# A change to a kernel

A Trainium2 kernel in raw Bass. Each change is traced through the code before it is run; then its result is given, and at the end why.

## The inputs

From the reference program:

~~~python
D_MODEL = 1024
BATCH = 1
SEQ = 2048
DEPTH = 2
DEC_BATCH = 1
DEC_SEQ = 32
PAST_LEN = 2048
CHUNK = 64
Q_BLOCK = 128
HEAD_DIM = 64
D_MIX = D_MODEL
A_WIDTH = D_MIX // 2
A_HEADS = A_WIDTH // HEAD_DIM
A_KV_HEADS = A_HEADS // 4
A_GROUP = A_HEADS // A_KV_HEADS
IDX_HEADS = A_HEADS
IDX_DIM = HEAD_DIM
IDX_W_SCALE = (IDX_HEADS * IDX_DIM) ** -0.5
TOPK_MAX = 256
B_WIDTH = D_MIX // 4
B_HEADS = B_WIDTH // HEAD_DIM
C_WIDTH = D_MIX // 4
C_HEADS = C_WIDTH // HEAD_DIM
ROPE_THETA = 10000.0
EPS = 1e-6
_SIZES = (A_WIDTH, A_KV_HEADS * HEAD_DIM, A_KV_HEADS * HEAD_DIM, A_WIDTH,
          IDX_HEADS * IDX_DIM, IDX_DIM, IDX_HEADS,
          B_WIDTH, B_WIDTH, B_WIDTH, B_WIDTH,
          C_WIDTH, C_WIDTH, C_WIDTH, C_WIDTH)
SPLIT_IDX = tuple(int(s) for s in np.cumsum(_SIZES)[:-1])
N_IN = int(sum(_SIZES))
kernel_name = 'hymba_dsa_hgrn2_retention_stream_step'
_drawn_inputs = setup_inputs
def setup_inputs(seed: int = 0) -> dict:
    key = jax.random.key(seed)
    ks = jax.random.split(key, 16)
    nrm = jax.random.normal
    f32 = jnp.float32
    return {
        'x_prompt': nrm(ks[0], (BATCH, SEQ, D_MODEL), f32),
        'x_sample': nrm(ks[1], (DEC_BATCH, DEC_SEQ, D_MODEL), f32),
        'cache_k': nrm(ks[2], (DEPTH, DEC_BATCH, PAST_LEN, A_KV_HEADS, HEAD_DIM), f32),
        'cache_v': nrm(ks[3], (DEPTH, DEC_BATCH, PAST_LEN, A_KV_HEADS, HEAD_DIM), f32),
        'cache_idx_k': nrm(ks[4], (DEPTH, DEC_BATCH, PAST_LEN, IDX_DIM), f32),
        'state_hgrn': 0.5 * nrm(ks[5], (DEPTH, DEC_BATCH, B_HEADS, HEAD_DIM, HEAD_DIM), f32),
        'state_ret': 4.0 * nrm(ks[6], (DEPTH, DEC_BATCH, C_HEADS, HEAD_DIM, HEAD_DIM), f32),
        'norm_g': 1.0 + 0.02 * nrm(ks[7], (DEPTH, D_MODEL), f32),
        'w_in': nrm(ks[8], (DEPTH, D_MODEL, N_IN), f32) * (D_MODEL ** -0.5),
        'q_norm_g': 1.0 + 0.02 * nrm(ks[9], (DEPTH, HEAD_DIM), f32),
        'k_norm_g': 1.0 + 0.02 * nrm(ks[10], (DEPTH, HEAD_DIM), f32),
        'hgrn_lb_logits': 0.5 * nrm(ks[11], (DEPTH, B_WIDTH), f32),
        'hgrn_norm_g': 1.0 + 0.02 * nrm(ks[12], (DEPTH, HEAD_DIM), f32),
        'ret_norm_g': 1.0 + 0.02 * nrm(ks[13], (DEPTH, HEAD_DIM), f32),
        'w_out': nrm(ks[14], (DEPTH, D_MIX, D_MODEL), f32) * (D_MIX ** -0.5),
    }
def setup_inputs(seed=0):
    import zlib
    import numpy as np
    out = dict(_drawn_inputs(seed))
    spreads = {}
    factors = {'q_norm_g': 27.395, 'hgrn_norm_g': 7.044, 'ret_norm_g': 6.365}
    for name, (base, spread) in spreads.items():
        noise = np.random.default_rng([zlib.crc32(name.encode()), seed]).standard_normal(out[name].shape)
        drawn = base * np.exp(spread * noise) if base else spread * noise
        out[name] = __import__('jax').numpy.asarray(drawn.astype(out[name].dtype))
    for name, factor in factors.items():
        out[name] = (out[name] * factor).astype(out[name].dtype)
    return out
~~~

## The kernel

This version passes the check below. Parts that the changes do not touch are left out, as marked.

~~~python
from contextlib import ExitStack
import numpy as np
import concourse.bass as bass
from concourse import mybir
F32 = mybir.dt.float32
BF16 = mybir.dt.bfloat16
I32 = mybir.dt.int32
ALU = mybir.AluOpType
ACT = mybir.ActivationFunctionType
AX_X = mybir.AxisListType.X
P = 128
HD = 64
# ... lines 13 to 18 left out
WIN = 32
# ... lines 20 to 22 left out
GROUPS = [("bqf", 512), ("big", 512), ("cqk", 512), ("cvg", 512), ("iq", 512), ("kvi", 328), ("aq", 512), ("ag", 512)]
GI = {n: i for i, (n, _) in enumerate(GROUPS)}
GOFF = {n: sum(w for _, w in GROUPS[:i]) for i, (n, _) in enumerate(GROUPS)}
N_IN = sum(w for _, w in GROUPS)
NG = len(GROUPS)
PJ_BANKS = 4
# ... lines 29 to 31 left out
class Steps:
    def __init__(self, eng, sem, base=0):
        self.eng, self.sem, self.base, self.n = eng, sem, base, 0
    def __call__(self, ins):
        self.n += 1
        ins.then_inc(self.sem, 1)
        self.eng.wait_ge(self.sem, self.base + self.n)
# ... lines 39 to 53 stand in the diff
        return nc.dram_tensor(name, shape, F32, kind="Internal").ap()
    kT_d, ikT_d = scratch("kT_d", [P, SEQ + TS]), scratch("ikT_d", [P, SEQ + TS])
    qT_d, iqT_d = scratch("qT_d", [NBLK, P, 4 * P]), scratch("iqT_d", [NBLK, P, 4 * P])
    iw_d, y_d = scratch("iw_d", [NBLK, P, 8]), scratch("y_d", [NBLK, P, D])
    def rows(b):
        return (b * P, P) if b < NB else (SEQ, TS)
    def recurrent_half(l, sem):
# ... lines 61 to 67 stand in the diff
            lrow = sb("lrow", [P, 2, P])
            ksc = sb("ksc", [P, 2, 4])
            gt = sb("gt", [P, 2, 2])
            bmask = sb("bmask", [P, P])
            ng = sb("ng", [P, DC])
            qg, kg = sb("qg", [P, HD]), sb("kg", [P, HD])
            hg, rg = sb("hg", [P, HD]), sb("rg", [P, HD])
            x = sb("x", [P, D])
            hT = sb("hT", [P, DC, P])
            bqf = sb("bqf", [P, 4, P])
            bi, egb, gb = sb("bi", [P, 256]), sb("egb", [P, 256]), sb("gb", [P, 256])
            cv, egc, gc = sb("cv", [P, 256]), sb("egc", [P, 256]), sb("gc", [P, 256])
# ... lines 80 to 102 left out
            sqa, junk = sb("sqa", [P, 512]), sb("junk", [P, D], BF16)
            def ps(name):
                return ctx.enter_context(nc.psum_tensor(name, [P, 512], F32))
            PJ = [ps(f"PJ{i}") for i in range(PJ_BANKS)]
            TR = [ps("TR0"), ps("TR1")]
            ATT, OU = ps("ATT"), ps("OU")
            trv = [t[:].rearrange("p (c t) -> p c t", c=4) for t in TR]
            consts, states_in, x_in = sem("consts"), sem("states_in"), sem("x_in")
            w_in_s = [sem(f"w_{n}") for n, _ in GROUPS]
# ... lines 112 to 135 left out
            def _(sp):
                def load_x(b):
                    r0, T = rows(b)
                    sp.dma_start(x[0:T, :], xs[l, r0:r0 + T, :]).then_inc(x_in, 16)
                load_x(0)
                for d, s in ((rope[:], c_rope[:, :, :]), (causal[:], c_causal[:, :]), (dmat[:], c_dmat[:, :, :]),
                             (lrow[:], c_lrow[:, :, :]), (ksc[:], c_ksc[:, :, :]), (gt[:], c_gt[:, :, :]),
                             (bmask[:], c_bmask[:, :]), (ng[:], norm_g[l, :, :]),
# ... lines 144 to 151 stand in the diff
                    o0 = r0 if b < NB else 0
                    if b == NB:
                        sp.wait_ge(sh_ok, 2 * NB)
                        for j in range(4):
                            sp.dma_start(hg_p[l, j, :, :], S2[64 * (j % 2):64 * (j % 2) + 64, j // 2, 64 * (j % 2):64 * (j % 2) + 64]).then_inc(st_st, 16)
                            sp.dma_start(rt_p[l, j, :, :], R2[64 * (j % 2):64 * (j % 2) + 64, j // 2, 64 * (j % 2):64 * (j % 2) + 64]).then_inc(st_st, 16)
# ... lines 158 to 161 left out
                    if b < NB:
# ... lines 163 to 195 left out
            def _(pe):
                mm = nc.tensor.matmul
                def transposes(dst, src, T):
                    for c, s in enumerate(src):
                        last = nc.tensor.transpose(dst[:, c, 0:T], s, ident[0:T, 0:T])
                    return last
                def x_transposes(t):
                    pe.wait_ge(h_ok, t + 1)
                    for half in range(2):
# ... lines 205 to 209 left out
                        for c in range(4):
                            k = 4 * half + c
                            last = nc.tensor.transpose(trv[bank][:, c, :], x[:, k * P:(k + 1) * P], ident[:])
                        last.then_inc(xT_ok, 1)
                def project(t, T, n):
                    g = GI[n]
                    wd = GROUPS[g][1]
                    if not isinstance(t, int) or t > 0 or g >= PJ_BANKS:
                        pn = GROUPS[(g - PJ_BANKS) % NG][0]
                        tt = t if g >= PJ_BANKS else t - 1
                        if pn in ACT_G:
                            pe.wait_ge(act_read, tt * len(ACT_G) + ACT_G[pn])
                        if pn in DVE_G:
# ... lines 223 to 230 stand in the diff
                    pe.wait_ge(hT_ok, 2 * t + 2)
                    project(t, T, "bqf")
                    project(t, T, "big")
                    pe.wait_ge(act_read, t * len(ACT_G) + ACT_G["bqf"])
                    wait(pe, hT_ok, 2 * t + 2)
# ... lines 236 to 244 left out
                    for p in range(2):
                        last = nc.tensor.transpose(TR[0][0:T, p * P:(p + 1) * P], k2T[:, p, 0:T], ident[:])
                    last.then_inc(k2t_ok, 1)
                    for h in (0, 2, 1, 3):
                        p, r = h // 2, slice(64 * (h % 2), 64 * (h % 2) + 64)
                        if h == 1:
                            last.then_inc(even_heads, 1)
                            pe.wait_ge(even_heads, 2 * t + 1)
                        for i in reversed(range(T // WIN)):
                            m = (WIN, 2 * WIN, P, P)[i]
                            q = qe if i == 0 else qw
                            last = mm(ATT[0:m, h * P + i * WIN:h * P + (i + 1) * WIN], kt[r, p, i, 0:m],
                                      q[r, p, i * WIN:(i + 1) * WIN], start=True, stop=True)
                    last.then_inc(atth_ok, 1)
# ... lines 259 to 262 left out
                    if isinstance(t, int) and t == NB:
# ... lines 264 to 268 left out
                    for h in (0, 2, 1, 3):
                        p, r = h // 2, slice(64 * (h % 2), 64 * (h % 2) + 64)
                        if h == 1:
                            last.then_inc(even_heads, 1)
                            pe.wait_ge(even_heads, 2 * t + 2)
                        last = mm(ATT[0:T, h * P:h * P + T], cqkT[r, 2 + p, 0:T], cqkT[r, p, 0:T], start=True, stop=True)
                    last.then_inc(attr_ok, 1)
# ... lines 276 to 280 left out
                    recurrence(T, cqs, R2, attr, cv, cks, or_ok)
                    project(t, T, "aq")
                    pe.wait_ge(ki_ok, t + 1)
                    for c, s in enumerate((ak, ik2)):
                        last = nc.tensor.transpose(trv[0][:, c, 0:T], s[0:T, :], ident[0:T, 0:T])
                    last.then_inc(kiT_ok, 1)
# ... lines 287 to 295 left out
                def recurrence(T, q, state, att, v, kend, done):
                    for p in range(2):
                        mm(OU[0:T, p * P:(p + 1) * P], q[:, p, 0:T], state[:, p, :], start=(p == 0), stop=False)
                    for h in range(4):
                        mm(OU[0:T, h * HD:(h + 1) * HD], att[0:T, h, 0:T], v[0:T, h * HD:(h + 1) * HD],
                           start=False, stop=(h == 3))
                    for p in range(2):
                        ke = kend[0:T, p, :] if len(kend.shape) == 3 else kend[0:T, p * P:(p + 1) * P]
                        last = mm(OU[:, 256 + p * P:256 + (p + 1) * P], ke, v[0:T, p * P:(p + 1) * P], start=True, stop=True)
                    last.then_inc(done, 1)
# ... lines 306 to 308 left out
                if NB > 1:
                    with pe.Fori(1, NB) as t:
                        block_of(t, P)
                block_of(NB, TS)
            @block.scalar
            def _(act):
                A = nc.scalar.activation
                def front(t, T):
                    act.wait_ge(x_in, 16 * t + 16)
                    A(junk[0:T, :], x[0:T, :], ACT.Square, accum_out=ssx[0:T, :]).then_inc(x_sq, 1)
                    act.wait_ge(x_rs, t + 1)
                    A(x[0:T, :], x[0:T, :], ACT.Copy, scale=rsx[0:T, 0:1]).then_inc(h_ok, 1)
                def read_proj(t, n):
                    act.wait_ge(proj, t * NG + GI[n] + 1)
                def block_of(t, T):
                    pj = {n: PJ[GI[n] % PJ_BANKS] for n in GI}
                    read_proj(t, "bqf")
                    wait(act, bqfT_ok, t)
                    A(bqf[0:T, :, :], pj["bqf"][0:T, :].rearrange("p (c n) -> p c n", c=4), ACT.Copy).then_inc(act_read, 1)
                    read_proj(t, "big")
                    wait(act, oh_ok, t)
                    A(bi[0:T, :], pj["big"][0:T, 0:256], ACT.Copy)
                    wait(act, yb_ok, 2 * t)
                    A(egb[0:T, :], pj["big"][0:T, 256:512], ACT.Exp, scale=-1.0).then_inc(act_read, 1)
                    act.wait_ge(bqfT_ok, t + 1)
                    A(ef[:, :, 0:T], trv[0][:, 2:4, 0:T], ACT.Exp, scale=-1.0).then_inc(ef_ok, 1)
                    A(bqT[:, :, 0:T], trv[0][:, 0:2, 0:T], ACT.Copy).then_inc(bq_copied, 1)
                    act.wait_ge(f_ok, t + 1)
                    A(fT[:, :, 0:T], fT[:, :, 0:T], ACT.Ln).then_inc(lf_ok, 1)
# ... lines 338 to 340 left out
                    A(qe[:, :, 0:T], bT[:, :, 0:T], ACT.Exp).then_inc(eb_ok, 1)
                    if T > WIN:
                        A(qw[:, :, WIN:T], bw[:, :, WIN:T], ACT.Exp).then_inc(eb_ok, 1)
                    else:
                        A(qw[:, :, 0:T], bT[:, :, 0:T], ACT.Exp).then_inc(eb_ok, 1)
                    for p in range(2):
                        A(k2T[:, p, 0:T], bT[:, p, 0:T], ACT.Exp, scale=-1.0, bias=bT[:, p, T - 1:T])
                        for i in range(T // WIN):
                            ref = 0.0 if i == 0 else bT[:, p, i * WIN - 1:i * WIN]
                            A(kt[:, p, i, 0:(i + 1) * WIN], bT[:, p, 0:(i + 1) * WIN], ACT.Exp, scale=-1.0, bias=ref)
                    A(elast[:], bT[:, :, T - 1], ACT.Exp).then_inc(kt_ok, 1)
                    read_proj(t, "cvg")
                    wait(act, or_ok, t)
                    A(cv[0:T, :], pj["cvg"][0:T, 0:256], ACT.Copy)
                    wait(act, yb_ok, 2 * t)
                    A(egc[0:T, :], pj["cvg"][0:T, 256:512], ACT.Exp, scale=-1.0).then_inc(act_read, 1)
                    act.wait_ge(cqkT_ok, t + 1)
                    wait(act, attr_ok, t)
                    A(cqkT[:, :, 0:T], trv[1][:, :, 0:T], ACT.Copy).then_inc(cqkT_c, 1)
                    act.wait_ge(k2t_ok, t + 1)
                    A(k2[0:T, :, :], TR[0][0:T, 0:256].rearrange("p (c n) -> p c n", c=2), ACT.Copy).then_inc(k2_ok, 1)
                    act.wait_ge(oh_ok, t + 1)
                    wait(act, msoh, 2 * t)
                    A(sqo[0:T, :], OU[0:T, 0:256], ACT.Square).then_inc(sqo_ok, 1)
# ... lines 365 to 367 left out
                    A(av[0:T, :], kvi[0:T, 128:256], ACT.Copy)
                    A(iw[0:T, :], kvi[0:T, 320:328], ACT.Copy, scale=IDX_W_SCALE).then_inc(av_ok, 1)
                    wait(act, msk, t)
                    A(sqk[0:T, :], kvi[0:T, 0:128], ACT.Square).then_inc(sqk_ok, 1)
                    act.wait_ge(iqT_ok, t + 1)
                    wait(act, st_iq, 16 * t)
                    A(iqT[:, :, 0:T], trv[1][:, :, 0:T], ACT.Copy).then_inc(iqT_c, 1)
                    act.wait_ge(or_ok, t + 1)
                    act.wait_ge(msoh, 2 * t + 1)
                    A(sqo[0:T, :], OU[0:T, 0:256], ACT.Square).then_inc(sqo_ok, 1)
# ... lines 378 to 380 left out
                    A(sqa[0:T, :], pj["aq"][0:T, :], ACT.Square).then_inc(act_read, 1)
# ... lines 382 to 385 left out
                    A(kiT[:, :, 0:T], trv[0][:, 0:2, 0:T], ACT.Copy).then_inc(kiT_c, 1)
                    read_proj(t, "ag")
                    wait(act, dve_read, t * len(DVE_G))
                    A(ega[0:T, :], pj["ag"][0:T, :], ACT.Exp, scale=-1.0).then_inc(act_read, 1)
                    act.wait_ge(aqT_ok, t + 1)
                    wait(act, st_q, 16 * t)
                    A(qT[:, :, 0:T], trv[1][:, :, 0:T], ACT.Copy).then_inc(aqT_c, 1)
# ... lines 393 to 397 left out
                if NB > 1:
                    with act.Fori(1, NB) as t:
                        block_of(t, P)
                block_of(NB, TS)
            @block.gpsimd
            def _(pool):
                def rsqrt(src_ok, done, out, in_, value):
                    pool.wait_ge(src_ok, value)
                    nc.gpsimd.tensor_tensor(out, in_, mhalf[0:in_.shape[0], 0:in_.shape[1]], ALU.pow).then_inc(done, 1)
# ... lines 407 to 416 left out
                if NB > 1:
                    with pool.Fori(1, NB) as t:
                        block_of(t, P)
                block_of(NB, TS)
            @block.vector
            def _(dve):
                V = nc.vector
                def bc(ap, shape, axis):
                    return ap.unsqueeze(axis).broadcast_to(shape)
# ... lines 426 to 428 left out
                def rotate(step, t, T, src, dst, nh, read=(), done=()):
# ... lines 430 to 432 left out
                    d4 = dst.rearrange("p (h g d) -> p h g d", g=2, d=HALF)
# ... lines 434 to 454 left out
                def block_of(t, T):
                    base = t * DVE_STEPS if isinstance(t, int) else dve.snap(t * DVE_STEPS)
                    n = [0]
                    def step(ins, done=None, value=None):
                        if done is not None:
                            ins.then_inc(done, 1)
# ... lines 461 to 463 left out
                        ins.then_inc(dve_step, 1)
# ... lines 465 to 469 left out
                    pj = {g: PJ[GI[g] % PJ_BANKS] for g in GI}
# ... lines 471 to 487 left out
                    step(V.tensor_tensor(gb3, gb3, bc(hg[0:T, :], h3, 1), ALU.mult))
# ... lines 489 to 518 left out
                    step(V.tensor_tensor(gc3, gc3, bc(rg[0:T, :], h3, 1), ALU.mult))
# ... lines 520 to 523 left out
                    for i in range(nw):
                        m = (i + 1) * WIN
                        tw = slice(i * WIN, m)
# ... lines 527 to 556 left out
                    step(V.tensor_tensor(k3, k3, bc(kg[0:T, :], [T, 2, HD], 1), ALU.mult))
# ... lines 558 to 566 left out
                    step(V.tensor_tensor(a3, a3, bc(qg[0:T, :], [T, 8, HD], 1), ALU.mult))
# ... lines 568 to 579 left out
                def x_mean_square(t):
                    dve.wait_ge(x_sq, t + 1)
                    V.tensor_scalar(ssx[:], ssx[:], 1.0 / D, EPS, ALU.mult, ALU.add).then_inc(x_ms, 1)
                def x_to_hT(t):
                    for half in range(2):
                        dve.wait_ge(xT_ok, 2 * t + half + 1)
                        V.tensor_tensor(hT[:, 4 * half:4 * half + 4, :], trv[1 - half],
                                        ng[:, 4 * half:4 * half + 4].unsqueeze(2).broadcast_to([P, 4, P]),
# ... lines 588 to 601 left out
                if NB > 1:
                    with dve.Fori(1, NB) as t:
                        block_of(t, P)
                block_of(NB, TS)
    def attention_half(l, sem):
        with ExitStack() as ctx:
            def sb(name, shape, dt=F32):
                return ctx.enter_context(nc.sbuf_tensor(name, shape, dt))
            wo = sb("w_out_sb", [P, DC, D])
            kT = [sb("kT_p", [P, SEQ]), sb("kT_s", [P, PAST + TS])]
# ... lines 612 to 618 stand in the diff
            WMAX = max(SEQ, PAST + TS)
            sc = [sb("sc0", [P, WMAX]), sb("sc1", [P, WMAX])]
            rl = sb("rl", [P, 4, 512])
            mneg = [sb("mneg0", [P, WMAX], BF16), sb("mneg1", [P, WMAX], BF16)]
            glo, ghi = sb("glo", [P, WMAX], BF16), sb("ghi", [P, WMAX], BF16)
            junk = sb("junkb", [P, 512], BF16)
            iqT, iw = sb("iqTb", [P, 2, 4 * P]), sb("iwb", [P, 2, 8])
            qT, qTb = sb("qTf", [P, 2, 4 * P]), sb("qTh", [P, 2, 4 * P], BF16)
            yt, xr = sb("yt", [P, 2, D]), sb("xr", [P, 2, D])
            pt = sb("pt", [P, 4, 512])
            oT = sb("oT", [P, 2, 512])
            yT = sb("yTb", [P, DC, P])
            on, rs = sb("on", [P, 512]), sb("rs", [P, 8])
            mxt, mx = sb("mxt", [P, 8, 5]), sb("mx", [P, 8])
            md = sb("md", [P, 8, P], BF16)
            small = {n: sb(n, [P, 1]) for n in "vmax vmin rng mid cnt dlt lo hi chi need".split()}
            stp = sb("stp", [P, NIT + 1])
# ... lines 636 to 642 stand in the diff
            def keys_of(b):
                return (0, (b + 1) * P, K_P) if b < NB else (1, PAST + TS, K_S)
            def searched(b):
                _, W, K = keys_of(b)
                return W > K
            def tiles(W):
# ... lines 649 to 654 stand in the diff
                return 8 * len(tiles(keys_of(b)[1])) if searched(b) else 0
            def n_qk(b):
                return 8 * len(tiles(keys_of(b)[1]))
            def n_main(b):
                return 2 * len(key_blocks(keys_of(b)[1]))
            block = ctx.enter_context(nc.Block())
            @block.sync
            def _(sp):
                def go(d, src, name):
# ... lines 664 to 670 stand in the diff
                    go(iw[0:T, b % 2, :], iw_d[b, 0:T, :], f"b_iq{b % 2}")
                def load_q(b):
                    r0, T = rows(b)
                    if b >= 2:
                        sp.wait_ge(s["qkt_ok"], before(b - 1, n_main))
                        sp.wait_ge(s["qb_ok"], b - 1)
                        sp.wait_ge(s["yX_ok"], b - 1)
                    go(qT[:, b % 2, 0:4 * T], qT_d[b, :, 0:4 * T], f"b_q{b % 2}")
                    go(yt[0:T, b % 2, :], y_d[b, 0:T, :], f"b_y{b % 2}")
                    if b >= 2:
                        sp.wait_ge(s[f"b_st{b % 2}"], 16 * (b // 2))
                    go(xr[0:T, b % 2, :], xs[l, r0:r0 + T, :], f"b_x{b % 2}")
                load_idx(0)
                load_q(0)
                go(kT[0][:], kT_d[:, 0:SEQ], "b_kp")
                go(ikT[0][:], ikT_d[:, 0:SEQ], "b_kp")
                for h in range(2):
                    go(va[0][:, :, h, 0:HD], v_p[l, :, h * HD:(h + 1) * HD].rearrange("(b p) d -> p b d", p=P), "b_vp")
# ... lines 689 to 704 stand in the diff
                        load_idx(b + 2)
                    if b >= 1:
                        q0, Tq = rows(b - 1)
                        sp.wait_ge(s["res_ok"], 2 * b)
                        go(xs[l + 1, q0:q0 + Tq, :], xr[0:Tq, (b - 1) % 2, :], f"b_st{(b - 1) % 2}")
# ... lines 710 to 712 left out
                go(xs[l + 1, r0:r0 + T, :], xr[0:T, (NBLK - 1) % 2, :], f"b_st{(NBLK - 1) % 2}")
                sp.wait_ge(s["b_st0"], 16 * ((NBLK + 1) // 2))
                sp.wait_ge(s["b_st1"], 16 * (NBLK // 2))
            @block.tensor
            def _(pe):
                mm = nc.tensor.matmul
                uses = [[], []]
                def bank(half, reader):
                    n = len(uses[half])
                    if n >= 2:
# ... lines 723 to 741 stand in the diff
                                r = slice(64 * half, 64 * half + 64)
                                n += 1
                                ps = bank(half, (s["max_ok"], n))
                                mm(ps[0:T, 0:wd], qTb[r, b % 2, p * T:(p + 1) * T], kTb[c][r, c0:c0 + wd],
                                   start=True, stop=True).then_inc(s["qk_ok"], 1)
                def indexer(b):
                    c, W, _ = keys_of(b)
                    T = rows(b)[1]
# ... lines 750 to 756 stand in the diff
                                r = slice(64 * half, 64 * half + 64)
                                n += 1
                                ps = bank(half, (s["relu_ok"], n))
                                mm(ps[0:T, 0:wd], iqT[r, b % 2, p * T:(p + 1) * T], ikT[c][r, c0:c0 + wd],
                                   start=True, stop=True).then_inc(s["idx_ok"], 1)
                def attention(b):
                    c, W, _ = keys_of(b)
# ... lines 764 to 768 left out
                    if b == 0:
                        pe.wait_ge(s["b_vp"], 32)
                    if b == NB:
                        pe.wait_ge(s["b_vs"], 64)
                    base = before(b, n_main)
                    steps = [(k0, kw, kv) for k0, kw in key_blocks(W) for kv in range(2)]
                    def logits(i):
                        k0, kw, kv = steps[i]
                        r = slice(64 * kv, 64 * kv + 64)
                        ps = bank(kv, (s["exp_ok"], base + i + 1))
                        mm(ps[0:kw, 0:4 * T], kT[c][r, k0:k0 + kw], qT[r, b % 2, 0:4 * T], start=True, stop=False)
                        mm(ps[0:kw, 0:4 * T], mneg[b % 2][0:T, k0:k0 + kw], identb[0:T, :, 0:T], start=False, stop=False)
                        mm(ps[0:kw, 0:4 * T], onesb[0:T, 0:kw], md[0:T, 4 * kv:4 * kv + 4, 0:T],
                           start=False, stop=True).then_inc(s["qkt_ok"], 1)
                    def values(i):
                        k0, kw, kv = steps[i]
                        pe.wait_ge(s["exp_ok"], base + i + 1)
                        mm(PV[kv][:, 0:4 * T], va[c][0:kw, k0 // P, kv, :], pt[0:kw, (base + i) % 4, 0:4 * T],
# ... lines 787 to 794 left out
                def out_transposes(b):
# ... lines 796 to 799 left out
                    for kv in range(2):
                        for p in range(4):
                            last = nc.tensor.transpose(X[kv][0:T, p * P:(p + 1) * P], oT[:, kv, p * T:(p + 1) * T], ident[:])
                        last.then_inc(s["oX_ok"], 1)
                def mixed_transposes(b):
                    T = rows(b)[1]
                    pe.wait_ge(s["on_ok"], b + 1)
                    for c in range(DC):
                        last = nc.tensor.transpose(X[c // 4][:, (c % 4) * P:(c % 4) * P + T], yt[0:T, b % 2, c * P:(c + 1) * P],
                                                   ident[0:T, 0:T])
                    last.then_inc(s["yX_ok"], 1)
                def project(b):
                    T = rows(b)[1]
                    pe.wait_ge(s["yT_ok"], b + 1)
                    if b == 0:
                        pe.wait_ge(s["b_wo"], 16)
                    for n in range(2):
                        for c in range(DC):
                            last = mm(X[n][0:T, :], yT[:, c, 0:T], wo[:, c, n * 512:(n + 1) * 512],
# ... lines 819 to 828 stand in the diff
                    if b >= 1:
                        out_transposes(b - 1)
                    if b + 1 < NBLK:
                        indexer(b + 1)
                    if b >= 1:
                        mixed_transposes(b - 1)
                        project(b - 1)
                    attention(b)
                out_transposes(NBLK - 1)
                mixed_transposes(NBLK - 1)
                project(NBLK - 1)
# ... lines 840 to 851 stand in the diff
                    T = rows(b)[1]
                    n = before(b, n_idx)
                    for c0, wd in tiles(keys_of(b)[1]):
                        for p in range(4):
                            for half in range(2):
# ... lines 857 to 860 left out
                                A(rl[0:T, (n - 1) % 4, 0:wd], sc_bank(half)[0:T, 0:wd], ACT.Relu).then_inc(s["relu_ok"], 1)
# ... lines 862 to 868 left out
                def exponentials(b):
                    c, W, _ = keys_of(b)
                    T = rows(b)[1]
                    n = before(b, n_main)
                    for k0, kw in key_blocks(W):
                        for kv in range(2):
# ... lines 875 to 878 left out
                            A(pt[0:kw, (n - 1) % 4, 0:4 * T], sc_bank(kv)[0:kw, 0:4 * T], ACT.Exp,
# ... lines 880 to 882 left out
                    for kv in range(2):
                        act.wait_ge(s["pv_ok"], n - 1 + kv)
                        A(oT[:, kv, 0:4 * T], PV[kv][:, 0:4 * T], ACT.Copy).then_inc(s["oT_ok"], 1)
                def mixed_copies(b):
                    T = rows(b)[1]
                    act.wait_ge(s["yX_ok"], b + 1)
                    if b >= 1:
# ... lines 890 to 896 stand in the diff
                    if b + 1 < NBLK:
                        indexer(b + 1)
                    if b >= 1:
                        mixed_copies(b - 1)
                    exponentials(b)
                mixed_copies(NBLK - 1)
            @block.gpsimd
            def _(pool):
                G = nc.gpsimd
                G.memset(va[0][:, :, :, HD:P], 1.0)
                G.memset(va[1][:, :, :, HD:P], 1.0)
                G.memset(onesb[:], 1.0)
                for i in range(4):
                    last = G.tensor_copy(identb[:, i, :], ident[:])
                last.then_inc(s["b_prep"], 1)
                pool.wait_ge(s["b_prep"], 1)
                def q_copy(b):
# ... lines 914 to 917 left out
                    G.tensor_copy(qTb[:, b % 2, 0:4 * T], qT[:, b % 2, 0:4 * T]).then_inc(s["qb_ok"], 1)
                def max_diagonals(b):
                    T = rows(b)[1]
                    pool.wait_ge(s["mx_ok"], b + 1)
                    if b >= 1:
                        pool.wait_ge(s["qkt_ok"], before(b, n_main))
# ... lines 924 to 934 stand in the diff
                    if b + 2 < NBLK:
                        q_copy(b + 2)
            @block.vector
            def _(dve):
                V = nc.vector
# ... lines 940 to 944 left out
                def maxima(b):
                    c, W, _ = keys_of(b)
# ... lines 947 to 949 left out
                    for j, (c0, wd) in enumerate(tiles(W)):
                        for p in range(4):
                            for half in range(2):
# ... lines 953 to 957 left out
                                V.tensor_tensor_reduce(out=junk[0:T, 0:wd], in0=sc_bank(half)[0:T, 0:wd],
                                                       in1=mneg[b % 2][0:T, c0:c0 + wd], scale=1.0, scalar=-3e38,
# ... lines 960 to 966 left out
                def normalise(b):
# ... lines 968 to 970 left out
                    for kv in range(2):
                        x3 = X[kv][0:T, :].rearrange("p (h d) -> p h d", h=4)
# ... lines 973 to 977 left out
                def accumulate(b):
                    if not searched(b):
                        return
                    T = rows(b)[1]
                    n = before(b, n_idx)
# ... lines 983 to 989 stand in the diff
                                n += 1
                                h = 4 * half + p
                                dve.wait_ge(s["relu_ok"], n)
                                src, w1 = rl[0:T, (n - 1) % 4, 0:wd], iw[0:T, b % 2, h:h + 1]
                                o = dst[0:T, c0:c0 + wd]
                                if p == 0 and half == 0:
                                    V.tensor_scalar(o, src, w1, None, ALU.mult).then_inc(s["acc_ok"], 1)
# ... lines 997 to 1001 left out
                def add_residual(b):
                    T = rows(b)[1]
                    dve.wait_ge(s[f"b_x{b % 2}"], 16 * (b // 2 + 1))
                    for n in range(2):
                        dve.wait_ge(s["op_ok"], 2 * b + n + 1)
                        o = xr[0:T, b % 2, n * 512:(n + 1) * 512]
                        V.tensor_tensor(o, o, X[n][0:T, :], ALU.add).then_inc(s["res_ok"], 1)
                def select(b):
# ... lines 1010 to 1014 left out
                    if not searched(b):
# ... lines 1016 to 1029 left out
                    if b < NB:
# ... lines 1031 to 1051 left out
                dve.wait_ge(s["b_const"], 16)
# ... lines 1053 to 1067 left out
    with ExitStack() as whole:
        def sem(name):
            return whole.enter_context(nc.semaphore(name))
        ident = whole.enter_context(nc.sbuf_tensor("ident", [P, P], F32))
        oml = whole.enter_context(nc.sbuf_tensor("oml", [P, DEPTH, 2], F32))
        lbt = whole.enter_context(nc.sbuf_tensor("lbt", [P, DEPTH, 2], F32))
        copied, lb_in, lb_step, lb_exp = sem("copied"), sem("lb_in"), sem("lb_step"), sem("lb_exp")
        with ExitStack() as ctx:
            lg = ctx.enter_context(nc.sbuf_tensor("lg", [P, DEPTH, 2], F32))
# ... lines 1077 to 1079 left out
            def _(sp):
                sp.dma_start(lg[:], lb_logits[:, :, :]).then_inc(lb_in, 16)
                sp.dma_start(ident[:], c_ident[:, :]).then_inc(lb_in, 16)
# ... lines 1083 to 1086 left out
            def _(act):
# ... lines 1088 to 1090 left out
            def _(dve):
# ... lines 1092 to 1094 left out
                for l in range(1, DEPTH):
                    step(nc.vector.tensor_tensor(mx[:], mx[:], lg[:, l, :], ALU.max))
                for l in range(DEPTH):
# ... lines 1098 to 1101 left out
                for l in range(1, DEPTH):
                    step(nc.vector.tensor_tensor(mx[:], mx[:], lg[:, l, :], ALU.add))
                step(nc.vector.reciprocal(mx[:], mx[:]))
                for l in range(DEPTH):
                    step(nc.vector.tensor_tensor(lg[:, l, :], lg[:, l, :], mx[:], ALU.mult))
                for l in range(1, DEPTH):
# ... lines 1108 to 1114 left out
        with nc.Fori(0, DEPTH) as l:
            recurrent_half(l, layer_sem)
            attention_half(l, layer_sem)
            with nc.Block() as block:
                @block.gpsimd
                def _(pool):
# ... lines 1121 to 1123 left out
def shape_constants(seq, past, ts):
    nb = seq // P
    half = HD // 2
    pos = np.zeros((nb + 1, P), np.float32)
    pos[:nb] = np.arange(seq, dtype=np.float32).reshape(nb, P)
    pos[nb, :ts] = past + np.arange(ts)
    freq = (10000.0 ** (-np.arange(half, dtype=np.float64) / half)).astype(np.float32)
    ang = (pos[:, :, None] * freq).astype(np.float32).astype(np.float64)
    rope = np.concatenate([np.cos(ang), np.sin(ang)], -1).astype(np.float32).transpose(1, 0, 2)
    lg = np.log(1.0 - np.exp(np.linspace(np.log(1.0 / 32), np.log(1.0 / 512), 4)))
    n = np.arange(P)
    diff = n[None, :] - n[:, None]
    dmat = np.where(diff[:, None, :] >= 0, np.exp(np.maximum(diff, 0)[:, None, :] * lg[None, :, None]), 0.0) * HD ** -0.5
    lrow = np.zeros((P, 2, P))
    ksc = np.zeros((P, 2, 4))
    gt = np.zeros((P, 2, 2))
    for p in range(2):
        for j in range(2):
            r = slice(64 * j, 64 * j + 64)
            lrow[r, p, :] = np.exp((n + 1.0) * lg[2 * p + j])
            for v, T in enumerate((P, ts)):
                gt[r, v, p] = np.exp(T * lg[2 * p + j])
    for v, T in enumerate((P, ts)):
        ksc[:T, v, :] = np.exp((T - 1.0 - n[:T])[:, None] * lg[None, :]) * HD ** -0.5
    bmask = np.kron(np.eye(2), np.ones((64, 64)))
    causal = (diff >= 0)
    return [np.ascontiguousarray(a.astype(np.float32)) for a in
            (rope, np.eye(P), causal, dmat, lrow, ksc, gt, bmask,
             np.broadcast_to(2.0 ** -np.arange(NIT + 1), (P, NIT + 1)))]
def column_order():
    sizes = [("aq", 512), ("ak", 128), ("av", 128), ("ag", 512), ("iq", 512), ("ik", 64), ("iw", 8), ("bq", 256),
             ("bf", 256), ("bi", 256), ("bg", 256), ("cq", 256), ("ck", 256), ("cv", 256), ("cg", 256)]
    at, cols = 0, {}
    for n, wd in sizes:
        cols[n] = np.arange(at, at + wd)
        at += wd
    pairs = [h for p in range(4) for h in (p, p + 4)]
    for n in ("aq", "iq"):
        cols[n] = cols[n].reshape(8, HD)[pairs].ravel()
    parts = {"bqf": "bq bf", "big": "bi bg", "cqk": "cq ck", "cvg": "cv cg", "iq": "iq", "kvi": "ak av ik iw",
             "aq": "aq", "ag": "ag"}
    return np.concatenate([cols[c] for n, _ in GROUPS for c in parts[n].split()])
def kernel(x_prompt, x_sample, cache_k, cache_v, cache_idx_k, state_hgrn, state_ret, norm_g, w_in, q_norm_g,
           k_norm_g, hgrn_lb_logits, hgrn_norm_g, ret_norm_g, w_out):
    import concourse.bacc as _bacc
    from concourse.bass_utils import run_bass_kernel_spmd as _run
    arr = [np.asarray(a) for a in (x_prompt, x_sample, cache_k, cache_v, cache_idx_k, state_hgrn, state_ret, norm_g,
                                   w_in, q_norm_g, k_norm_g, hgrn_lb_logits, hgrn_norm_g, ret_norm_g, w_out)]
    xp, xsm, ck, cv, ci, sh, sr, ng, wi, qg, kg, lb, hg, rg, wo = arr
    depth, d = ng.shape
# ... lines 1174 to 1183 stand in the diff
    nc = _bacc.Bacc("TRN2", target_bir_lowering=False, num_devices=1)
    arrays, args = {}, []
    for i, a in enumerate(ins):
        a = np.ascontiguousarray(a)
        arrays[f"in_{i}"] = a
        args.append(nc.dram_tensor(f"in_{i}", a.shape, mybir.dt.from_np(a.dtype), kind="ExternalInput").ap())
    for i, shape in enumerate(outs):
        args.append(nc.dram_tensor(f"out_{i}", shape, F32, kind="ExternalOutput").ap())
# ... lines 1192 to 1194 left out
    y = x[depth]
    return (y[None, :seq], y[None, seq:], k.reshape(depth, 1, seq, 2, HD), v.reshape(depth, 1, seq, 2, HD),
            ik.reshape(depth, 1, seq, HD), h[:, None], rt[:, None], ks.reshape(depth, 1, ts, 2, HD),
            vs.reshape(depth, 1, ts, 2, HD), iks.reshape(depth, 1, ts, HD), hs[:, None], rs[:, None])
~~~

## The check

Each version is built for the chip and then run in the instruction-level simulator with its race detector on. The run must end, and the outputs must be finite and agree with the reference within bounds. A version can fail by a data race, a semaphore race, a deadlock, NaN or inf, wrong values, a read of memory that it has not written, or a refusal by the build. The simulator fills memory that was never written with NaN and refuses most reads of bytes that still belong to an earlier tile. The race detector takes semaphore waits and drains, with what follows from them, as order. Queue order serves between TensorE's matmuls and transposes, except in the row-tile case below; on another engine it does not order a compute instruction's write after an earlier compute instruction's read, whatever the distance. It also counts as data races, when nothing orders them, two engines on one PSUM bank and 32-partition quadrant, reads included; two matmuls from different row tiles of one tiling mode into one bank and quadrant; and two Pool instructions in which different Q7 cores both read or both write the same 16 partitions, the cores being counted from each operand's start partition. A wait on an engine's compute instruction covers its earlier compute instructions. Most reads of SBUF or PSUM bytes last written under another tensor's name are refused, padding included.

## Change 1, to the kernel above

~~~diff
--- before.py
+++ after.py
@@ -39,15 +39,13 @@
 def build(nc, xin, cache_k, cache_v, cache_i, st_h, st_r, norm_g, w_in, q_g, k_g, lb_logits, h_g, r_g, w_out,
           c_rope, c_ident, c_causal, c_dmat, c_lrow, c_ksc, c_gt, c_bmask, c_pow,
           xs, k_p, v_p, ik_p, hg_p, rt_p, k_s, v_s, ik_s, hg_s, rt_s):
-    DEPTH, D, _ = w_in.shape
+    DEPTH, D = w_in.shape[0], w_out.shape[3]
     DC = D // P
     SEQ = k_p.shape[1]
     TS = k_s.shape[1]
-    PAST = cache_k.shape[1]
+    PAST = cache_k.shape[2]
     NB = SEQ // P
     NPB = PAST // P
-    KEYS = max(SEQ, PAST + TS)
-    NKB = NB + 1 if SEQ >= PAST + TS else NPB + 1
     K_P, K_S = min(256, SEQ // 4), min(256, (PAST + TS) // 4)
     NBLK = NB + 1
     def scratch(name, shape):
@@ -61,7 +59,7 @@
         with ExitStack() as ctx:
             def sb(name, shape, dt=F32):
                 return ctx.enter_context(nc.sbuf_tensor(name, shape, dt))
-            w = sb("w_in_sb", [P, DC, N_IN])
+            w = sb("w_in_sb", [P, DC * N_IN])
             rope = sb("rope", [P, NBLK, HD])
             causal = sb("causal", [P, P])
             dmat = sb("dmat", [P, 4, P])
@@ -144,8 +142,8 @@
                              (qg[:], q_g[l, :, :]), (kg[:], k_g[l, :, :]), (hg[:], h_g[l, :, :]), (rg[:], r_g[l, :, :])):
                     sp.dma_start(d, s).then_inc(consts, 16)
                 for g, (n, wd) in enumerate(GROUPS):
-                    sp.dma_start(w[:, :, GOFF[n]:GOFF[n] + wd], w_in[l, :, GOFF[n]:GOFF[n] + wd]
-                                 .rearrange("(c p) n -> p c n", p=P)).then_inc(w_in_s[g], 16)
+                    cols = slice(DC * GOFF[n], DC * (GOFF[n] + wd))
+                    sp.dma_start(w[:, cols], w_in[l, :, cols]).then_inc(w_in_s[g], 16)
                 for b in range(NBLK):
                     r0, T = rows(b)
                     dst_k, dst_v, dst_i = (k_p, v_p, ik_p) if b < NB else (k_s, v_s, ik_s)
@@ -223,8 +221,9 @@
                             pe.wait_ge(dve_read, tt * len(DVE_G) + DVE_G[pn])
                     if isinstance(t, int) and t == 0:
                         pe.wait_ge(w_in_s[g], 16)
+                    wg = w[:, DC * GOFF[n]:DC * (GOFF[n] + wd)].rearrange("p (c n) -> p c n", c=DC)
                     for c in range(DC):
-                        last = mm(PJ[g % PJ_BANKS][0:T, 0:wd], hT[:, c, 0:T], w[:, c, GOFF[n]:GOFF[n] + wd],
+                        last = mm(PJ[g % PJ_BANKS][0:T, 0:wd], hT[:, c, 0:T], wg[:, c, :],
                                   start=(c == 0), stop=(c == DC - 1))
                     last.then_inc(proj, 1)
                 def block_of(t, T):
@@ -612,7 +611,6 @@
             kTb = [sb("kTb_p", [P, SEQ], BF16), sb("kTb_s", [P, PAST + TS], BF16)]
             ikT = [sb("ikT_p", [P, SEQ]), sb("ikT_s", [P, PAST + TS])]
             va = [sb("va_p", [P, NB, 2, P]), sb("va_s", [P, NPB + 1, 2, P])]
-            stage = sb("stage", [P, NPB, P])
             identb = sb("identb", [P, 4, P], BF16)
             onesb = sb("onesb", [P, P], BF16)
             pw = sb("pw", [P, NIT + 1])
@@ -636,7 +634,7 @@
             SC = [[ctx.enter_context(nc.psum_tensor(f"SC{h}{i}", [P, 512], F32)) for i in range(2)] for h in range(2)]
             PV = [ctx.enter_context(nc.psum_tensor(f"PV{i}", [P, 512], F32)) for i in range(2)]
             X = [ctx.enter_context(nc.psum_tensor(f"X{i}", [P, 512], F32)) for i in range(2)]
-            names = ("b_wo b_kp b_ks b_stage b_vp b_vs b_const b_prep ctr ctr_c b_iq0 b_iq1 b_q0 b_q1 b_y0 b_y1 b_x0 b_x1 b_st0 b_st1 "
+            names = ("b_wo b_kp b_ks b_vp b_vs b_const b_prep kb_ok b_iq0 b_iq1 b_q0 b_q1 b_y0 b_y1 b_x0 b_x1 b_st0 b_st1 "
                      "idx_ok relu_ok acc_ok qk_ok max_ok qkt_ok exp_ok pv_ok oT_ok oX_ok on_ok yX_ok yT_ok op_ok "
                      "res_ok md_ok mx_ok mneg_ok qb_ok b_step x_read")
             s = {n: sem(n) for n in names.split()}
@@ -649,6 +647,8 @@
                 return [(c, min(512, W - c)) for c in range(0, W, 512)]
             def key_blocks(W):
                 return [(c, min(P, W - c)) for c in range(0, W, P)]
+            def idx_load(b):
+                return sum(searched(i) for i in range(b % 2, b + 1, 2))
             def before(b, f):
                 return sum(f(i) for i in range(b))
             def n_idx(b):
@@ -664,7 +664,9 @@
                     sp.dma_start(d, src).then_inc(s[name], 16)
                 def load_idx(b):
                     r0, T = rows(b)
-                    if b >= 2:
+                    if not searched(b):
+                        return
+                    if b >= 2 and searched(b - 2):
                         sp.wait_ge(s["idx_ok"], before(b - 1, n_idx))
                         sp.wait_ge(s["acc_ok"], before(b - 1, n_idx))
                     go(iqT[:, b % 2, 0:4 * T], iqT_d[b, :, 0:4 * T], f"b_iq{b % 2}")
@@ -689,16 +691,15 @@
                 go(pw[:], c_pow[:, :], "b_const")
                 load_idx(1)
                 load_q(1)
-                go(wo[:], w_out[l, :, :].rearrange("(c p) n -> p c n", p=P), "b_wo")
+                go(wo[:], w_out[l, :, :, :], "b_wo")
                 go(kT[1][:, PAST:PAST + TS], kT_d[:, SEQ:SEQ + TS], "b_ks")
                 go(ikT[1][:, PAST:PAST + TS], ikT_d[:, SEQ:SEQ + TS], "b_ks")
                 for h in range(2):
-                    go(va[1][:, 0:NPB, h, 0:HD], cache_v[l, :, h * HD:(h + 1) * HD].rearrange("(b p) d -> p b d", p=P), "b_vs")
+                    go(va[1][:, 0:NPB, h, 0:HD], cache_v[l, :, :, h * HD:(h + 1) * HD], "b_vs")
                     go(va[1][0:TS, NPB, h, 0:HD], v_s[l, :, h * HD:(h + 1) * HD], "b_vs")
-                go(stage[:], cache_k[l, :, :].rearrange("(b p) d -> p b d", p=P), "b_stage")
-                sp.wait_ge(s["ctr"], NPB)
+                go(kT[1][:, 0:PAST], cache_k[l, :, :], "b_ks")
                 for h in range(2):
-                    go(stage[:, :, h * HD:(h + 1) * HD], cache_i[l, :, :].rearrange("(b p) d -> p b d", p=P), "b_stage")
+                    go(ikT[1][h * HD:(h + 1) * HD, 0:PAST], cache_i[l, :, :], "b_ks")
                 for b in range(NBLK):
                     r0, T = rows(b)
                     if b + 2 < NBLK:
@@ -723,19 +724,13 @@
                         pe.wait_ge(*uses[half][n - 2])
                     uses[half].append(reader)
                     return SC[half][n % 2]
-                def cache_transposes():
-                    for which in range(2):
-                        pe.wait_ge(s["b_stage"], 16 if which == 0 else 48)
-                        for i in range(NPB):
-                            n = which * NPB + i
-                            if n >= 2:
-                                pe.wait_ge(s["ctr_c"], n - 1)
-                            nc.tensor.transpose(X[n % 2][:, 0:P], stage[:, i, :], ident[:]).then_inc(s["ctr"], 1)
                 def logit_maxima(b):
                     c, W, _ = keys_of(b)
                     T = rows(b)[1]
                     n = before(b, n_qk)
                     pe.wait_ge(s["qb_ok"], b + 1)
+                    if b in (0, NB):
+                        pe.wait_ge(s["kb_ok"], 1 if b == 0 else 2)
                     for c0, wd in tiles(W):
                         for p in range(4):
                             for half in range(2):
@@ -750,7 +745,9 @@
                     if not searched(b):
                         return
                     n = before(b, n_idx)
-                    pe.wait_ge(s[f"b_iq{b % 2}"], 32 * (b // 2 + 1))
+                    pe.wait_ge(s[f"b_iq{b % 2}"], 32 * idx_load(b))
+                    if b == NB:
+                        pe.wait_ge(s["b_ks"], 80)
                     for c0, wd in tiles(W):
                         for p in range(4):
                             for half in range(2):
@@ -819,10 +816,7 @@
                                       start=(c == 0), stop=(c == DC - 1))
                         last.then_inc(s["op_ok"], 1)
                 pe.wait_ge(s["b_prep"], 1)
-                cache_transposes()
-                pe.wait_ge(s["ctr_c"], 2 * NPB)
                 pe.wait_ge(s["b_kp"], 32)
-                pe.wait_ge(s["b_ks"], 32)
                 indexer(0)
                 for b in range(NBLK):
                     logit_maxima(b)
@@ -840,12 +834,6 @@
             @block.scalar
             def _(act):
                 A = nc.scalar.activation
-                def cache_copies():
-                    for n in range(2 * NPB):
-                        dst = (kT if n < NPB else ikT)[1]
-                        i = n % NPB
-                        act.wait_ge(s["ctr"], n + 1)
-                        A(dst[:, i * P:(i + 1) * P], X[n % 2][:, 0:P], ACT.Copy).then_inc(s["ctr_c"], 1)
                 def indexer(b):
                     if not searched(b):
                         return
@@ -890,7 +878,6 @@
                         act.wait_ge(s["op_ok"], 2 * b)
                     A(yT[:, 0:4, 0:T], X[0][:].rearrange("p (c t) -> p c t", c=4)[:, :, 0:T], ACT.Copy)
                     A(yT[:, 4:8, 0:T], X[1][:].rearrange("p (c t) -> p c t", c=4)[:, :, 0:T], ACT.Copy).then_inc(s["yT_ok"], 1)
-                cache_copies()
                 indexer(0)
                 for b in range(NBLK):
                     skip_maxima(b)
@@ -924,11 +911,10 @@
                     G.tensor_tensor(md[0:T, :, 0:T], identb[0:T, 0, 0:T].unsqueeze(1).broadcast_to([T, 8, T]),
                                     mx[0:T, :].unsqueeze(2).broadcast_to([T, 8, T]), ALU.mult).then_inc(s["md_ok"], 1)
                 pool.wait_ge(s["b_kp"], 32)
-                G.tensor_copy(kTb[0][:], kT[0][:])
+                G.tensor_copy(kTb[0][:], kT[0][:]).then_inc(s["kb_ok"], 1)
                 q_copy(0)
-                pool.wait_ge(s["ctr_c"], NPB)
-                pool.wait_ge(s["b_ks"], 32)
-                G.tensor_copy(kTb[1][:], kT[1][:])
+                pool.wait_ge(s["b_ks"], 80)
+                G.tensor_copy(kTb[1][:], kT[1][:]).then_inc(s["kb_ok"], 1)
                 q_copy(1)
                 for b in range(NBLK):
                     max_diagonals(b)
@@ -983,7 +969,7 @@
                     for half in range(2):
                         count[half] += n_idx(b) // 2
                     dst = sc[b % 2]
-                    dve.wait_ge(s[f"b_iq{b % 2}"], 32 * (b // 2 + 1))
+                    dve.wait_ge(s[f"b_iq{b % 2}"], 32 * idx_load(b))
                     for c0, wd in tiles(keys_of(b)[1]):
                         for p in range(4):
                             for half in range(2):
@@ -1174,10 +1160,13 @@
     seq, ts, past = xp.shape[1], xsm.shape[1], ck.shape[2]
     def over_partitions(g):
         return np.broadcast_to(g[:, None, :], (depth, P, g.shape[1]))
-    ins = [np.concatenate([xp[0], xsm[0]], 0), ck.reshape(depth, past, 2 * HD), cv.reshape(depth, past, 2 * HD),
-           ci.reshape(depth, past, HD), sh[:, 0], sr[:, 0], ng.reshape(depth, d // P, P).transpose(0, 2, 1),
-           wi[:, :, column_order()], over_partitions(qg), over_partitions(kg), lb.reshape(depth, 2, P).transpose(2, 0, 1), over_partitions(hg),
-           over_partitions(rg), wo] + shape_constants(seq, past, ts)
+    wi = wi[:, :, column_order()].reshape(depth, d // P, P, N_IN).transpose(0, 2, 1, 3)
+    w_cols = np.concatenate([wi[..., GOFF[n]:GOFF[n] + wd].reshape(depth, P, -1) for n, wd in GROUPS], -1)
+    ins = [np.concatenate([xp[0], xsm[0]], 0), ck.reshape(depth, past, 2 * HD).transpose(0, 2, 1),
+           cv.reshape(depth, past // P, P, 2 * HD).transpose(0, 2, 1, 3), ci[:, 0].transpose(0, 2, 1), sh[:, 0], sr[:, 0], ng.reshape(depth, d // P, P).transpose(0, 2, 1),
+           w_cols, over_partitions(qg), over_partitions(kg), lb.reshape(depth, 2, P).transpose(2, 0, 1), over_partitions(hg),
+           over_partitions(rg),
+           wo.reshape(depth, d // P, P, d).transpose(0, 2, 1, 3)] + shape_constants(seq, past, ts)
     outs = [(depth + 1, seq + ts, d), (depth, seq, 128), (depth, seq, 128), (depth, seq, HD), (depth, 4, HD, HD),
             (depth, 4, HD, HD), (depth, ts, 128), (depth, ts, 128), (depth, ts, HD), (depth, 4, HD, HD),
             (depth, 4, HD, HD)]
~~~

### Trace

1. The hunks, in order.
 - Shapes: `D` now comes from `w_out.shape[3]`, `PAST` from `cache_k.shape[2]`; `KEYS` and `NKB` are removed.
 - `w_in_sb` becomes `[P, DC * N_IN]`; its loads take `DC*GOFF` column ranges; `project` views them through `wg`.
 - Tensor `stage` is removed, and so are semaphores `b_stage`, `ctr`, `ctr_c`; `kb_ok` is added.
 - `idx_load` is added; `load_idx` returns early for unsearched blocks; PE and DVE waits use `idx_load`.
 - `wo`, `va[1]`, `kT[1]`, `ikT[1]` load from host-rearranged arrays; `b_ks` now totals more.
 - `cache_transposes` and `cache_copies` are removed, with the waits around them.
 - Pool increments `kb_ok` after each `kTb` copy; `logit_maxima` waits on it.
 - The host rearranges `wi`, `ck`, `cv`, `ci`, `wo`.

2. Shapes. SEQ 2048, TS 32, d 1024, so NB = 16, NBLK = 17. `wo.reshape(depth, 8, 128, 1024).transpose(0, 2, 1, 3)` is (2,128,8,1024), so `shape[3]` is 1024 and DC = 8. `ck.reshape(depth, past, 128).transpose(0, 2, 1)` is (2,128,2048), so `shape[2]` is 2048 and NPB = 16. Both agree with the former values. No printed line uses `KEYS` or `NKB`; the omitted lines cannot be checked for them.

3. Input weights. `wi` becomes (2,128,8,3912), element [l,p,c,n] being row c*128+p, as the old `(c p) n -> p c n` gave. Each group slice flattens to 8*wd with c outer. For "bqf" the columns are 0:4096; for "kvi", GOFF is 5*512 = 2560 and the range is 20480:23104, 2624 wide = 8*328; "ag" ends at 8*3912 = 31296, the tensor's width. Does the view match? `rearrange("p (c n) -> p c n", c=DC)` gives `wg[:, c, :]` as wd unit-step columns on 128 partitions, the same matmul operand as before. Each group still increments its own `w_in_s[g]` once by 16 and PE waits 16. Partition size is 125184 bytes, unchanged.

4. `wo` and `va[1]`. `w_out[l, :, :, :]` is [128,8,1024], matching `wo`; one increment, wait 16. `cv` becomes (2,128,16,128), position b*128+p at [p,b], as before; the slice is [128,16,64], matching `va[1][:, 0:NPB, h, 0:HD]`. Four DMAs still make 64 on `b_vs`, matching `pe.wait_ge(s["b_vs"], 64)`.

5. Cached keys. The old path transposed `stage[:, i, :]`, putting key feature f on partition f and position i*128+p on the column. `cache_k[l, :, :]` is exactly [128,2048] in that layout. The old index path loaded the 64 features twice across 128 columns; the new one writes `cache_i[l]`, [64,2048], to partitions 0:64 and 64:128. `ci[:, 0].transpose(0, 2, 1)` is (2,64,2048). Columns 2048:2080 come from `kT_d` and `ikT_d`. All bytes of both tensors are written under their own names, by DMA from DRAM into SBUF, which is legal.

6. Does `b_ks` = 80 cover everything? Increments: two slices of new keys, one `kT[1]`, two `ikT[1]`: 5*16 = 80. The Trainium skill's DMA page warns that an intermediate count does not say which bytes landed; both printed waits, PE's and Pool's, require the full total, so no different subset can satisfy them.

7. The readers of those tensors. Pool copies `kT[1]` after `pool.wait_ge(s["b_ks"], 80)`. PE reads `ikT[1]` only in `indexer(16)`, called at b = 15, past `if b == NB: pe.wait_ge(s["b_ks"], 80)`. PE reads `kT[1]` in `attention(16)`, later in PE's stream. `searched(16)` is true (2080 > 256), so the wait is not skipped by the early return.

8. `kTb`. `logit_maxima(0)` waits `kb_ok` ≥ 1, behind Pool's first copy; blocks 1 to 15 read the same tensor after that wait. Block 16 waits for 2. Could the second increment satisfy the wait for 1 early? Both come from Pool copies in order, and a wait on an engine's compute instruction covers its earlier compute instructions. The `qb_ok` wait remains too.

9. Skipped index loads. K_P = 256: block 0 has W = 128, block 1 W = 256, neither searched since the test is strict; block 2 has 384. `idx_load(2)` = 1, `idx_load(3)` = 1, `idx_load(4)` = 2, `idx_load(15)` = 7, `idx_load(16)` = 8. Each searched load adds 32 to its parity's semaphore, so waits are 32, 32, 64, ..., 224 and 256, exactly the increments issued. All pending increments are waited for by the end.

10. Reuse of `iqT` and `iw`. Loads 2 and 3 write slots nobody has used in this half; their old thresholds, before(1) and before(2), were 0 anyway. Load 4 waits `idx_ok` and `acc_ok` ≥ before(3) = n_idx(2) = 8, one tile with 8 uses. That places PE's reads and DVE's `iw` reads before the overwrite, and also PE's and DVE's waits for 32 before the next increments. Load 16 waits before(15), which includes block 14. Both readers return before touching the slot when a block is unsearched.

11. Waits lost with the removed blocks.
 - PE lost `b_stage`, `ctr_c` and the early `b_ks` wait; keys are covered by steps 6 to 8, `b_kp` 32 remains, and `b_prep` remains.
 - ACT lost `ctr`; its copies wrote only `kT[1]` and `ikT[1]`, now DMA's. Its later printed reads wait on `pv_ok` or `yX_ok`.
 - Pool lost `ctr_c`, replaced by 80.
 - SP lost `ctr`, which guarded the second fill of the removed `stage`.
 - Banks X lose an early writer and reader. `normalise` reads X rows 0:T, within the 512 columns that four 128-wide transposes in `out_transposes` write first; `mixed_copies` reads 0:T columns, which `mixed_transposes` writes. No stale bytes are newly exposed.

12. Can it deadlock? SP's printed startup loads carry no wait for blocks 0 and 1, so Pool's 80 arrives without PE or ACT. Pool then issues the second `kb_ok` before its main loop. SP's iteration b asks for `indexer(b)`, whose load was issued two iterations earlier; nothing waits on unsearched loads.

13. Space shrinks: `stage` was 16*128*4 = 8192 bytes per partition, and two semaphores fewer are used. Names `b_stage`, `ctr`, `ctr_c` appear on no remaining printed line; omitted lines are unseen.

14. No fault was found. The riskiest new access is PE's read of `ikT[1]` and `kT[1]` straight after five unordered DMAs, closed by `pe.wait_ge(s["b_ks"], 80)`, with the `kTb` read closed by `kb_ok`. The forecast is that the version passes.

Verdict before the run: it passes the check (chance of passing: 93 in 100).

### Result

The version passed the check.

## Why change 1 passed

A near version failed with a data race:

~~~text
RaceCondition: Single-core race (core 0)
WRITE(iqTb) without proper synchronization with prior op WRITE(iqTb) that updates b_iq0 to 16, but this WRITE only waited on b_iq0 >= 0. Both are SDMA packets (numbered per (queue, engine) ring, over the whole run, in the order their producers registered them): prior is packets on HWDGE queue of SP (qSPDynamicHW) engines 0,1,2,3,4,5,6,7,8,9,10,11,12,13,14,15 (#251 on engine 0); current is packets on HWDGE queue of SP (qSPDynamicHW) engines 0,1,2,3,4,5,6,7,8,9,10,11,12,13,14,15 (#276 on engine 0): same ring (engine 0), but no packet from #251 up to (not including) #276 carries DMB or WB, and a  [cut]
[cut]
~~~

From that version to this one:

~~~diff
--- before.py
+++ after.py
@@ -648,4 +648,6 @@
             def key_blocks(W):
                 return [(c, min(P, W - c)) for c in range(0, W, P)]
+            def idx_load(b):
+                return sum(searched(i) for i in range(b % 2, b + 1, 2))
             def before(b, f):
                 return sum(f(i) for i in range(b))
@@ -663,5 +665,7 @@
                 def load_idx(b):
                     r0, T = rows(b)
-                    if b >= 2:
+                    if not searched(b):
+                        return
+                    if b >= 2 and searched(b - 2):
                         sp.wait_ge(s["idx_ok"], before(b - 1, n_idx))
                         sp.wait_ge(s["acc_ok"], before(b - 1, n_idx))
@@ -742,5 +746,5 @@
                         return
                     n = before(b, n_idx)
-                    pe.wait_ge(s[f"b_iq{b % 2}"], 32 * (b // 2 + 1))
+                    pe.wait_ge(s[f"b_iq{b % 2}"], 32 * idx_load(b))
                     if b == NB:
                         pe.wait_ge(s["b_ks"], 80)
@@ -966,5 +970,5 @@
                         count[half] += n_idx(b) // 2
                     dst = sc[b % 2]
-                    dve.wait_ge(s[f"b_iq{b % 2}"], 32 * (b // 2 + 1))
+                    dve.wait_ge(s[f"b_iq{b % 2}"], 32 * idx_load(b))
                     for c0, wd in tiles(keys_of(b)[1]):
                         for p in range(4):
~~~

The weakest place is slot 0 of `iqT`. Blocks 0 and 1 have W = 128 and 256 against K_P = 256, so `searched` is false and `n_idx` is 0.

In the near version `load_idx(0)` still wrote slot 0, and `load_idx(2)` rewrote it after waiting only for `before(1, n_idx)` = 0. No wait separated the two writes. The message says this: a WRITE(iqTb) follows one "that updates b_iq0 to 16" and "only waited on b_iq0 >= 0". The pair is loads 0 and 2: load 0's write of `iqT` makes the first increment of `b_iq0`, to 16, and load 2's is the only later write of slot 0 with a threshold of 0. Both used the same ring, which the Trainium skill's DMA page says does not order completion.

Here `if not searched(b): return` drops loads 0 and 1, so load 2 is slot 0's first write. `idx_load` lowers the reader waits to match: 32 for block 2, where the old formula asks 64. From load 4 on, the thresholds are real: `before(3, n_idx)` = 8.

In the kernel before the change the zero threshold also stood. `sp.wait_ge(s["ctr"], NPB)` likely protected it: PE raised `ctr` after the full `b_stage` count of a later SP load, and that page says a semaphore write lands after the engine's earlier writes. Change 1 removes that wait.

On a chip. No chip run of this version is shown, and a pass in the simulator leaves that open.

The trace in hindsight. The forecast was right. Step 10 decided it: loads 2 and 3 "write slots nobody has used in this half", with old thresholds of 0; step 9's counts (32, 64, 224, 256) recount correctly.

Step 11 is false: ACT's "later printed reads wait on `pv_ok` or `yX_ok`". Its printed reads of `sc_bank` feed `relu_ok` and `pt`, and their waits are left out.

Step 14 ranked the `b_ks` reads as riskiest; the near run shows the slot reload was. Steps 2 and 13 left doubts about unseen uses of removed names, which the pass settles.

To carry over. When a change removes a startup wait on a DMA-issuing queue, recompute each slot-reuse threshold for the first trips: one that evaluates to 0 orders nothing, so either the earlier load must go or another wait must cover it, with reader counts adjusted.
